# A change to a kernel

A Trainium2 kernel in raw Bass. Each change is traced through the code before it is run; then its result is given, and at the end why.

## The inputs

From the reference program:

~~~python
D_MODEL = 2048
BATCH = 1
SEQ = 512
DEPTH = 1
DEC_BATCH = 8
DEC_SEQ = 1
PAST_LEN = 2048
PAGE_SIZE = 128
N_HEADS = 16
N_KV_HEADS = 2
HEAD_DIM = 64
GROUP = N_HEADS // N_KV_HEADS
ATTN_WIDTH = N_HEADS * HEAD_DIM
KV_WIDTH = N_KV_HEADS * HEAD_DIM
WINDOW = 128
BLOCK = WINDOW
ROPE_THETA = 10000.0
CONV_WIDTH = D_MODEL // 2
CONV_K = 3
D_FF = 5632
PLE_DIM = 256
RMS_EPS = 1e-6
IN_COLS = ATTN_WIDTH + 2 * KV_WIDTH + 3 * CONV_WIDTH + 2 * D_MODEL
kernel_name = "hybrid_swa_sink_shortconv_convffn_step"
_drawn_inputs = setup_inputs
def setup_inputs(seed: int = 0) -> dict:
    key = jax.random.key(seed)
    ks = jax.random.split(key, 26)
    f32 = jnp.float32
    def nrm(k, shape, scale=1.0):
        return jax.random.normal(k, shape, f32) * scale
    def gain(k):
        return 1.0 + 0.05 * jax.random.normal(k, (DEPTH, D_MODEL), f32)
    return {
        "x_prompt": nrm(ks[0], (BATCH, SEQ, D_MODEL)),
        "x_sample": nrm(ks[1], (DEC_BATCH, DEC_SEQ, D_MODEL)),
        "state_attn_k": nrm(ks[2], (DEPTH, DEC_BATCH, WINDOW, N_KV_HEADS, HEAD_DIM)),
        "state_attn_v": nrm(ks[3], (DEPTH, DEC_BATCH, WINDOW, N_KV_HEADS, HEAD_DIM)),
        "state_conv": nrm(ks[4], (DEPTH, DEC_BATCH, CONV_K - 1, CONV_WIDTH)),
        "state_ffn_conv": nrm(ks[5], (DEPTH, DEC_BATCH, CONV_K - 1, D_FF)),
        "p_prompt": nrm(ks[6], (DEPTH, BATCH, SEQ, PLE_DIM)),
        "p_sample": nrm(ks[7], (DEPTH, DEC_BATCH, DEC_SEQ, PLE_DIM)),
        "norm_mix_pre": gain(ks[8]),
        "norm_mix_post": gain(ks[9]),
        "norm_ffn_pre": gain(ks[10]),
        "norm_ffn_post": gain(ks[11]),
        "w_in": nrm(ks[12], (DEPTH, D_MODEL, IN_COLS), D_MODEL ** -0.5),
        "attn_sinks": nrm(ks[13], (DEPTH, N_HEADS), 0.5),
        "conv_w": nrm(ks[14], (DEPTH, CONV_K, CONV_WIDTH), CONV_K ** -0.5),
        "w_attn_branch": nrm(ks[15], (DEPTH, ATTN_WIDTH, D_MODEL), ATTN_WIDTH ** -0.5),
        "w_conv_branch": nrm(ks[16], (DEPTH, CONV_WIDTH, D_MODEL), CONV_WIDTH ** -0.5),
        "b_gate": nrm(ks[17], (DEPTH, 2, D_MODEL), 0.02),
        "w_o": nrm(ks[18], (DEPTH, D_MODEL, D_MODEL), D_MODEL ** -0.5),
        "w_ffn_up": nrm(ks[19], (DEPTH, D_MODEL, 2 * D_FF), D_MODEL ** -0.5),
        "ffn_conv_w": nrm(ks[20], (DEPTH, CONV_K, D_FF), CONV_K ** -0.5),
        "ffn_conv_b": nrm(ks[21], (DEPTH, D_FF), 0.02),
        "w_ffn_down": nrm(ks[22], (DEPTH, D_FF, D_MODEL), D_FF ** -0.5),
        "w_ple": nrm(ks[23], (DEPTH, PLE_DIM, D_MODEL), PLE_DIM ** -0.5),
        "w_ple_gate": nrm(ks[24], (DEPTH, D_MODEL, D_MODEL), D_MODEL ** -0.5),
    }
def setup_inputs(seed=0):
    import zlib
    import numpy as np
    out = dict(_drawn_inputs(seed))
    spreads = {}
    factors = {'attn_sinks': 8.0, 'b_gate': 8.0, 'ffn_conv_b': 5.062}
    for name, (base, spread) in spreads.items():
        noise = np.random.default_rng([zlib.crc32(name.encode()), seed]).standard_normal(out[name].shape)
        drawn = base * np.exp(spread * noise) if base else spread * noise
        out[name] = __import__('jax').numpy.asarray(drawn.astype(out[name].dtype))
    for name, factor in factors.items():
        out[name] = (out[name] * factor).astype(out[name].dtype)
    return out
~~~

## The kernel

This version passes the check below. Parts that the changes do not touch are left out, as marked.

~~~python
from contextlib import ExitStack
import concourse.bass as bass
from concourse import mybir
import numpy as np
P = 128
D = 2048
KD = D // P
TP, TS = 512, 8
T = TP + TS
HALF = T // 2
HD, NH, NKV, GRP = 64, 16, 2, 8
KA = NH * HD // P
FF = 5632
KF = FF // P
PLE = 256
KP = PLE // P
BLK = 128
# ... lines 18 to 20 left out
KH = 8
U_Q, U_CONV, U_SIG = 2, 6, 18
U_O, N_O = 32, KD // 2
U_UP = U_O + KD // 2
U_DOWN = U_UP + KF
DOWN_NK = (8, 8, 6)
U_GATE = U_DOWN + 8 * 3
U_END = U_GATE + KD // 2
SETS = ((0, U_O, 8), (U_O, 8, 8), (U_UP, KF, 8),
        (U_DOWN, 8, 8), (U_DOWN + 8, 8, 8), (U_DOWN + 16, 8, 6), (U_GATE, 8, 8))
NBR = 2 * KD
BR_H = 14 * U_O
PLE_H = 14 * U_UP + 2 * NBR
NPH = 8
R_BR = U_O + 1
R_PLE = R_BR + NBR // 4 + KD // 2
NR = R_PLE + 1 + U_END - U_UP
def kind(u):
    return "g" if u < U_Q or u >= U_SIG else "q" if u < U_CONV else "CuB"[(u - U_CONV) % 3]
def gate_of(u):
    return u if u < U_Q else u - U_SIG + U_Q
ATT = {U_CONV + 7: 0, U_CONV + 10: 1, **{U_SIG + n: n + 2 for n in range(14)}}
LAST = max(ATT)
TURN = {u + 1: n for u, n in ATT.items() if u != LAST}
STORING = [u for u in range(U_O) if kind(u) in "qgB"]
def stores_before(u):
    return sum(w < u and w % 2 == u % 2 for w in STORING)
def h_of(u, j, h=0):
    return 14 * u + 2 * j + h + (2 * NBR if u >= U_O else 0) + (NPH if u >= U_UP else 0)
def r_of(u):
    return u + 1 + (NBR // 4 if u >= U_O else 0) + (1 if u >= U_UP else 0)
# ... lines 52 to 59 left out
def build(nc, sstream, x_in, p_in, chan_in, sinkp_in, sinks_in, cstate_in, fstate_in,
# ... lines 61 to 64 left out
    with ExitStack() as ctx:
# ... lines 66 to 145 left out
        a_st = [sub(f"a_st{i}", [P, 2, BLK]) for i in range(2)]
# ... lines 147 to 196 left out
        pair = [ctx.enter_context(nc.psum_tensor(f"pair{i}", [P, 2, 512], f32)) for i in range(4)]
        bank = [pair[2][:, 0, :], pair[2][:, 1, :], pair[3][:, 0, :], pair[3][:, 1, :]]
# ... lines 199 to 202 left out
        def set_of(u):
            return max(s for s, (u0, _, _) in enumerate(SETS) if u >= u0)
        def is_first(u):
            return u == SETS[set_of(u)][0]
        def is_last(u):
# ... lines 208 to 221 stand in the diff
        def used_by(n):
            u, j, h = SPLIT[n]
            if u == "br":
                return BR_H + 2 * j + h
            return PLE_H + j if u == "ple" else h_of(u, j, h)
        def split_src(n):
            u, j, h = SPLIT[n]
# ... lines 229 to 242 left out
        HOLDS = [("11", "12", t2, "21", "4", b22, "6")
                 for t2, b22 in (("E", "A"), ("E", "A"), ("E", "A"), ("A", "E"), ("E", "A"),
                                 ("A", "E"), ("A", "E"))]
        S_GATE = len(SETS) - 1
        def halves(s, h):
            kh = SETS[s][2] // 2
            return slice(h * kh, (h + 1) * kh)
        def raw_of(s, j):
            if s == S_GATE and j in (0, 3, 5):
# ... lines 252 to 254 left out
        def b12_of(s):
            return y_sb[:, 0:KH, HALF:T] if s == S_GATE else slot_raw["12"]
        def lo_of(s, j):
            return slot_lo[HOLDS[s][j]]
        def slot_free(eng, s, j):
            if s == 1:
                eng.wait_ge(v_used, BR_H + 2 * NBR)
            elif s:
                before = HOLDS[s - 1].index(HOLDS[s][j])
                eng.wait_ge(v_used, h_of(SETS[s][0] - 1, before, 1) + 1)
# ... lines 265 to 318 left out
        pv_ready = sem("pv_ready")
        a_rdy = sem("a_rdy")
        a_stored = [sem(f"a_stored{i}") for i in range(2)]
# ... lines 322 to 335 left out
        v_lo_rdy = sem("v_lo_rdy")
        v_used = sem("v_used")
# ... lines 338 to 342 left out
        o_rdy = sem("o_rdy")
# ... lines 344 to 379 left out
        def _(sp):
            def load(r, parts=(2, 0, 1, 3)):
                nk = DOWN_NK[2] if r_of(U_DOWN + 16) <= r < r_of(U_GATE) else KH
                for q in parts:
                    if r - 2 == 0:
                        sp.wait_ge(kv_used, (8, 16, 8, 16)[q])
                    elif R_BR <= r - 2 < R_BR + NBR // 4:
                        sp.wait_ge(v_lo_rdy, s_of("br", 4 * (r - 2 - R_BR) + q, 1) + 1)
                    elif r - 2 == R_PLE:
# ... lines 389 to 395 stand in the diff
                    sp.dma_start(s_raw[r % 2][q][:, 0:nk * P], sstream[r, q, :, 0:nk * P])\
                      .then_inc(s_rdy[r % 2][q], 16)
            def x_rows(k0, k1):
# ... lines 399 to 421 left out
            def h_store(u):
                if u < 0 or kind(u) in "Cu":
                    return
                if kind(u) == "q":
                    sp.wait_ge(rope_done, 2 * (u - U_Q) + 2)
                    dram = q_scr[:, 2 * (u - U_Q):2 * (u - U_Q) + 2, :]
# ... lines 428 to 443 left out
            for u in range(U_O - 1):
                h_store(u - 1)
                load(r_of(u) + 2)
            u = U_O - 1
# ... lines 448 to 450 left out
            sp.wait_ge(v_used, h_of(u, 1, 1) + 1)
# ... lines 452 to 457 left out
            sp.wait_ge(v_used, h_of(u, 6, 1) + 1)
            for i in range(2):
                sp.wait_ge(a_stored[i], 16 * 8)
                sp.wait_ge(h_stored[i], 16 * stores_before(U_O + i))
# ... lines 462 to 469 left out
            def product_done(u, j):
                sp.wait_ge(v_used, h_of(u, j, 1) + 1)
            PIECES = (("11", 0, 0), ("12", 0, 1), ("21", 1, 0), ("22", 1, 1))
            def x_piece(u, dram, n, slot):
                name, upper, half = PIECES[n]
                product_done(u, HOLDS[set_of(u)].index(slot))
                sp.dma_start(slot_raw[slot], dram[:, upper * KH:(upper + 1) * KH,
                                                  half * HALF:(half + 1) * HALF])\
                  .then_inc(x_ld[n], 16)
            def f_piece(u, c, n):
                s, nk = c + 3, DOWN_NK[c]
                name, upper, half = PIECES[n]
                slot = HOLDS[s][5] if name == "22" else name
                product_done(u, HOLDS[s - 1].index(slot))
                k0 = 16 * c + upper * nk
                sp.dma_start(slot_raw[slot][:, 0:nk, :], f_scr[half, :, k0:k0 + nk, :])\
# ... lines 486 to 493 left out
            for u in range(U_O, U_O + 7):
# ... lines 495 to 537 left out
            for c in range(3):
# ... lines 539 to 545 left out
                else:
                    for i in range(4):
                        sp.wait_ge(x_stored[i], 16)
                    for n, slot in ((0, "11"), (1, "12"), (3, "A"), (2, "21")):
                        x_piece(u, x_scr, n, slot)
                load(r_of(u) + 2)
            def gate_in(i):
# ... lines 553 to 559 stand in the diff
                    sp.wait_ge(gated, 2 * i - 2)
                sp.dma_start((pl_sb[i % 2] if i else pl_first)[:, :, :], ple_scr[:, 2 * i:2 * i + 2, :])\
                  .then_inc(pl_in[i % 2], 16)
                if i >= 3:
# ... lines 564 to 579 left out
            load(r_of(U_GATE) + 2)
# ... lines 581 to 583 left out
            for i in range(1, 8):
                u = U_GATE + i
                if u + 2 < U_END:
# ... lines 587 to 596 left out
        def _(pe):
# ... lines 598 to 619 left out
            def rotate(r):
                u = U_Q + r // 2
# ... lines 622 to 634 left out
            def v_turn():
                for b in range(NB):
                    pe.transpose(bank[2][:, b * P:(b + 1) * P], vT_sb[:, b * P:(b + 1) * P],
                                 ident[:, :])
                pe.transpose(bank[3][0:TS, 0:P], vT_sb[:, TP:T], ident[:, :]).then_inc(v_turned, 1)
            def sample_scores():
# ... lines 641 to 644 left out
                for g in range(NKV):
                    for n in range(TS):
                        r = 32 * (2 * g + n % 2)
                        mm = pe.matmul(bank[2 * g][r:r + GRP, (n // 2) * P:(n // 2 + 1) * P],
# ... lines 649 to 651 left out
            def sample_turn():
                pe.wait_ge(ss_prob, 1)
                for n in range(TS // 2):
                    mm = pe.transpose(bank[1][:, n * SR:(n + 1) * SR], ss_sb[:, n, :],
                                      ident[0:SR, 0:SR])
                mm.then_inc(ss_turned, 1)
            def sample_values():
                pe.wait_ge(ss_copied, 1)
                for g in range(NKV):
                    for n in range(TS):
                        r = 32 * (2 * g + n % 2)
                        mm = pe.matmul(bank[0][HD * g:HD * g + HD, n * TS:(n + 1) * TS],
# ... lines 664 to 666 left out
            def scores(n):
# ... lines 668 to 673 left out
                for g in range(NKV):
                    for v in range(2):
                        mm = pe.matmul(bank[g][:, v * 256:(v + 1) * 256],
# ... lines 677 to 680 left out
            def turn(n):
                pe.wait_ge(prob_ready, n + 1)
                if n:
                    pe.wait_ge(a_rdy, n)
                for g in range(NKV):
                    for j in range(2):
                        for v in range(2):
                            mm = pe.transpose(bank[2 + g][:, j * 256 + v * P:j * 256 + (v + 1) * P],
                                              s_sb[:, 2 * g + v, j * P:(j + 1) * P], ident[:, :])
                    mm.then_inc(pT_ready, 1)
            def values(n):
                blk = n // 4
                pe.wait_ge(pT_out, 2 * n + 2)
                for g in range(NKV):
                    for j in range(2):
                        mm = pe.matmul(bank[2][HD * g:HD * g + HD, 0:256],
                                       v_tok[:, blk + j, HD * g:HD * g + HD],
                                       pT_sb[:, 2 * g + j, :], start=(j == 0), stop=(j == 1))
                mm.then_inc(pv_ready, 1)
            def between(u):
                if u - 1 in range(U_Q, U_CONV):
                    r = 2 * (u - 1 - U_Q)
# ... lines 703 to 710 left out
                if u in TURN or u in ATT:
                    here[-1] = lambda: (turn(TURN[u]) if u in TURN else None,
                                        scores(ATT[u]) if u in ATT else None)
                if u in TURN:
                    here[2] = lambda: values(TURN[u])
                if u == LAST:
                    here[4] = lambda: turn(ATT[u])
                    here[5] = lambda: values(ATT[u])
                return here
            banks = [(0, 0), (0, 1), (1, 0), (1, 1)]
            def bank_of(j, parity):
                a, b = banks[(parity, 3, parity, 2, parity, 3, parity)[j]]
                return pair[a][:, b, 0:HALF]
            def banks_free(u, j, parity):
                if j == 0 and not (isinstance(u, int) and u < 2):
                    pe.wait_ge(c21_out, u - 1)
                if j == 1 and not (isinstance(u, int) and u == 0):
                    pe.wait_ge(c12_out, u)
                if j == 2:
                    pe.wait_ge(r1_out, u + 1)
                if j == 3 and not (isinstance(u, int) and u == 0):
                    pe.wait_ge(c11_out, u)
                if j == 4:
                    pe.wait_ge(r2_out, u + 1)
                if j == 5:
# ... lines 736 to 748 stand in the diff
                            pe.wait_ge(s_rdy[r % 2][{0: 0, 3: 1, 6: 3}[j]], need)
                        else:
                            pe.wait_ge({1: s1_done, 2: s2_done, 4: s3_done, 5: s4_done}[j],
                                       2 * u + h + 1)
                        if j in (1, 2, 4, 6):
                            pe.wait_ge({1: t1_done, 2: t2_done, 4: t3_done, 6: t4_done}[j],
                                       2 * s + h + 1)
                        elif 3 <= s <= 5:
                            pe.wait_ge(f_in[{0: 0, 3: 2, 5: 3}[j]], 16 * (s - 2))
# ... lines 758 to 784 stand in the diff
                                mm = pe.matmul(out, wt[:, slot, kk * P:kk * P + P], r[:, k, :],
                                               start=j in (0, 1, 3) and k == 0 and n == 0,
                                               stop=k == nk - 1 and n == 2,
                                               skip_group_check=True)
                        mm.then_inc(v_used, 1)
                    if j in also:
                        also[j]()
# ... lines 792 to 801 stand in the diff
                    mm = pe.matmul(pair[2][:, h, 0:HALF], ones[:, :], sq_acc[:, h, :],
                                   start=True, stop=True)
                mm.then_inc(sum_ready, 1)
            def ple_tile(t):
# ... lines 806 to 816 left out
                if t % 2 == 0:
                    pe.wait_ge(v_lo_rdy, PLE_S + i + 1)
# ... lines 819 to 825 left out
                mm.then_inc(v_used if t % 2 else ple_done, 1)
            first_unit(0)
            for u in range(1, U_O):
                unit(0, u, u % 2, between(u))
            def branch_step(m, p, n):
                if isinstance(m, int) and m == 0:
                    pe.wait_ge(m_ready, 16)
                elif isinstance(m, int) and m == 1:
                    pe.wait_ge(a_rdy, 16)
# ... lines 835 to 838 left out
                for h in range(2):
                    pe.wait_ge(v_lo_rdy, 2 * m + (BR_S + h + 1))
                    slot = (BR_S + 2 * p + h) % 4
                    for kk in range(4):
                        k = 4 * h + kk
                        if isinstance(m, int) and m == 0:
                            pe.wait_ge(br_rdy, k + 1)
                        for i, (wt, r) in enumerate(((v_hi, br_hi[n]), (v_hi, br_lo[n]),
                                                     (v_lo, br_hi[n]))):
                            for half in range(2):
                                mm = pe.matmul(pair[2 + p][:, half, 0:HALF],
                                               wt[:, slot, kk * P:kk * P + P],
                                               r[:, k, half * HALF:(half + 1) * HALF],
                                               start=k == 0 and i == 0, stop=k == KA - 1 and i == 2)
                    mm.then_inc(v_used, 1)
# ... lines 854 to 861 left out
            units(1)
# ... lines 863 to 880 left out
            for s in range(2, S_GATE + 1):
                if s == S_GATE:
                    half_sum(2 + 4 * N_O + 4 * 8)
                units(s)
        @block.scalar
        def _(act):
# ... lines 887 to 893 left out
            for k in range(KD):
                act.wait_ge(x_part[[a <= k < b for a, b in X_PARTS].index(True)], 32)
# ... lines 896 to 899 left out
                nc.scalar.activation(x_tile(k), x_tile(k), ACT.Copy,
# ... lines 901 to 904 left out
            def v_high(n):
                if n >= len(SPLIT):
                    return
                if n >= 4:
                    act.wait_ge(v_used, used_by(n - 4) + 1)
                u, j, h = SPLIT[n]
                r, q, src = split_src(n)
                if q is None:
                    act.wait_ge({1: s1_done, 2: s2_done, 4: s3_done, 5: s4_done}[j], 2 * u + h + 1)
                else:
                    act.wait_ge(s_rdy[r % 2][q], 16 * (r // 2 + 1))
                width = src.shape[1]
                nc.scalar.activation(v_hi[:, n % 4, 0:width], src, ACT.Copy).then_inc(v_hi_rdy, 1)
            def o_high(s, j):
                u0 = SETS[s][0]
                if s == 1 and j <= 4:
                    act.wait_ge(v_used, BR_H + (NBR if j < 4 else 2 * NBR))
                elif s == 2 and j == 0:
                    act.wait_ge(v_used, PLE_H + NPH)
                elif s:
                    act.wait_ge(v_used, h_of(u0 - 1, j, 1) + 1)
# ... lines 926 to 929 left out
                if s == S_GATE and j == 6:
                    act.wait_ge(y_stored[0], 32)
                for h in range(2):
# ... lines 933 to 936 left out
                    else:
                        act.wait_ge((h_rdy, merged_ready, h2_rdy, None, None, None, xn_rdy)[s],
                                    (KD if s == S_GATE else 0) + (4 * h + 4 if j == 0 else KH + 4 * h + 4))
                    nc.scalar.activation(o_hi[j][:, halves(s, h), :], raw_of(s, j)[:, halves(s, h), :],
                                         ACT.Copy).then_inc(o_hi_rdy, 1)
            def copied(u, j, dst, done):
                act.wait_ge(v_used, h_of(u, j, 1) + 1)
                a, b = ((0, u % 2), (1, 1), (0, u % 2))[j]
                nc.scalar.activation(dst, pair[a][:, b, 0:HALF], ACT.Copy).then_inc(done, 1)
            def first_unit(s, evac):
                u = SETS[s][0]
                nxt = s_of(u + 1, 0)
                o_high(s, 0)
                evac(u, 0)
                evac(u, 3)
                o_high(s, 1)
                evac(u, 5)
                o_high(s, 2)
                o_high(s, 3)
                o_high(s, 4)
                v_high(nxt)
                v_high(nxt + 1)
                o_high(s, 5)
                evac(u, 9)
                evac(u, 11)
                v_high(nxt + 2)
                v_high(nxt + 3)
# ... lines 964 to 971 stand in the diff
            def by(s, evac, first=None, last=14):
                u0, n, _ = SETS[s]
                first_unit(s, first or evac)
                for u in range(u0 + 1, u0 + n):
                    unit(u, evac, 16 if u == U_O - 1 else 18 if u == U_UP - 1 else 14 if u == u0 + n - 1 else 18)
            def sq_count(u, m):
                return 4 * (u - U_O) + m if u < U_UP else 1 + 4 * N_O + 4 * (u - U_DOWN - 16) + m
            def y_square(u, m):
# ... lines 980 to 982 left out
                i = (u - U_O) if u < U_UP else (u - U_DOWN - 16)
# ... lines 984 to 988 left out
            def y_evac(squares, copies):
                def evac(u, i):
                    n = (u - U_O) if u < U_UP else (u - U_DOWN) % 8
# ... lines 992 to 994 left out
                    if copies and i == (0 if is_first(u) else 1):
# ... lines 996 to 1000 left out
                    if squares:
# ... lines 1002 to 1005 left out
                        if i == 0 and not is_first(u):
                            y_square(u - 1, 2)
                        if i == 2 and not is_first(u):
                            y_square(u - 1, 3)
                return evac
            def p_high():
                act.wait_ge(p_ready, 16)
                for k in range(KP):
                    nc.scalar.activation(p_hi[:, k, :], p_raw[:, k, :], ACT.Copy).then_inc(p_split_hi, 1)
# ... lines 1015 to 1033 left out
            def turned(n):
                for g in range(NKV):
                    act.wait_ge(pT_ready, 2 * n + g + 1)
                    if n:
                        act.wait_ge(pv_ready, n)
# ... lines 1039 to 1044 stand in the diff
                    if m:
                        act.wait_ge(b_rdy, 2 * m - 1 + n)
                    c = C_CONVW + 2 * KA + 2 * m + n
                    nc.scalar.activation(cv[n][:, 0:TP], d_h[(U_CONV + 3 * m + 1) % 2][:, n, 0:TP],
                                         ACT.Copy, scale=chan[:, c:c + 1]).then_inc(cv_tap, 1)
            def sample_scaled():
                act.wait_ge(ss_ready, 2)
                act.wait_ge(pool_set, 4)
                for r in (64, 96):
                    nc.scalar.activation(ss_sb[r:r + GRP, :, :],
                                         bank[2][r:r + GRP, :].rearrange("p (n s) -> p n s", n=TS // 2),
                                         ACT.Copy, scale=SCALE).then_inc(ss_scaled, 1)
# ... lines 1057 to 1061 left out
            def h_evac(u, i):
# ... lines 1063 to 1065 left out
                if i == (0 if is_first(u) else 1):
# ... lines 1067 to 1080 left out
                    conv_first((u - U_CONV) // 3)
                if u == U_CONV + 3 and i == 4:
                    sample_scaled()
                if u == U_CONV + 3 and i == 7:
# ... lines 1085 to 1094 stand in the diff
                if n:
                    act.wait_ge(v_used, h_of(U_O - 1, 6, 1) + 1)
                nc.scalar.activation(br_hi[n][:, k, :], br_raw[n][:, k, :], ACT.Copy)\
                  .then_inc(br_hi_rdy, 1)
            for k in range(KA):
                if k == 0:
                    act.wait_ge(v_used, h_of(U_O - 1, 3, 1) + 1)
                br_high(0, k)
            v_high(BR_S + 2)
            v_high(BR_S + 3)
            sigmoid_g(U_O - 1, 0)
            sigmoid_g(U_O - 1, 1)
            warm(ACT.Sqrt, 2)
            for m in range(NBR):
                if m + 2 < NBR:
                    v_high(BR_S + 2 * m + 4)
                    v_high(BR_S + 2 * m + 5)
# ... lines 1112 to 1116 left out
            def ple_evac(t):
                if t % 2 == 0:
                    act.wait_ge(ple_done, t // 2 + 1)
                else:
                    act.wait_ge(v_used, PLE_H + t // 2 + 1)
                if t < 4:
                    act.wait_ge(v_used, h_of(U_UP - 1, 6, 1) + 1)
                nc.scalar.activation(two(ple_sb[:, t, :]), both((3, 1, 0)[t % 3]), ACT.Copy)\
                  .then_inc(ple_free, 1)
            def square_x(n):
# ... lines 1127 to 1129 left out
                if n == 0:
                    act.wait_ge(v_used, h_of(U_UP - 1, 5, 1) + 1)
                nc.scalar.activation(sq_x[n % 4][:, :], y_sb[:, n, :], ACT.Square)\
                  .then_inc(xsq_ready, 1)
            for t in range(6):
                ple_evac(t)
                if t % 2 and t < 4:
                    v_high(PLE_S + 4 + t // 2)
            root(1)
            v_high(PLE_S + 6)
            for n in range(KD):
# ... lines 1141 to 1143 left out
                if n == 7:
                    v_high(PLE_S + 7)
# ... lines 1146 to 1158 left out
            def tap(t):
# ... lines 1160 to 1162 left out
                nc.scalar.activation(fcv[:, 0:TP], fzb[t % 2][:, 0:TP], ACT.Copy,
                                     scale=chan[:, C_FCONVW + t:C_FCONVW + t + 1]).then_inc(conv_tap, 1)
            def up_evac(u, i):
# ... lines 1166 to 1169 left out
                if i == (0 if is_first(u) else 1):
# ... lines 1171 to 1196 left out
            y_square(U_GATE - 1, 2)
            y_square(U_GATE - 1, 3)
            root(3)
            warm(ACT.Sigmoid, 5)
            def d_of(u):
                return d_first if u == U_GATE else d_sb[u % 2]
# ... lines 1203 to 1207 left out
            def gate_evac(u, i):
                g = u - U_GATE
# ... lines 1210 to 1214 left out
                if i == (0 if is_first(u) else 1):
                    if g == 0:
                        act.wait_ge(v_used, h_of(u - 1, 6, 1) + 1)
                    if g == 1:
                        act.wait_ge(x2_stored[0], 16)
                        act.wait_ge(o_rdy, 14 * S_GATE + 2)
                        act.wait_ge(t3_done, 2 * S_GATE + 2)
# ... lines 1222 to 1230 left out
            by(S_GATE, gate_evac)
            sigmoid(U_END - 1, 0)
            sigmoid(U_END - 1, 1)
        @block.vector
        def _(dve):
# ... lines 1236 to 1264 left out
            def states():
                dve.wait_ge(tab_ready, 16 * 8)
                for nb, wcol, state, dst in ((KA, C_CONVW, cst_sb, cs_s), (KF, C_FCONVW, fst_sb, fs_s)):
                    if nb == KF:
                        dve.wait_ge(state_done, 1)
                    for j, o_ in ((0, dst), (1, cst_tmp)):
                        st.done(dve.tensor_tensor(
                            o_[:, 0:nb, :], state[:, :, :, j],
                            chan[:, wcol + nb * j:wcol + nb * (j + 1)].unsqueeze(2)
                            .to_broadcast([P, nb, TS]), ALU.mult))
                    st.wait()
                    dve.tensor_tensor(dst[:, 0:nb, :], dst[:, 0:nb, :], cst_tmp[:, 0:nb, :],
                                      ALU.add).then_inc(state_done, 1)
            def kv_evac(n):
                dve.wait_ge(kv_used, KD)
                dve.tensor_tensor(two((k_in, vT_sb)[n][:, :]), both(2 + n), two(rstd[:, :]), ALU.mult)\
                   .then_inc(kv_out, 1)
# ... lines 1282 to 1289 left out
            def cosine(r):
                src = d_h[(U_Q + r // 2) % 2][:, r % 2, :] if r < KA else k_in[:, :]
                dve.wait_ge(rope_rot, r + 1)
                dve.tensor_tensor(src, src, cos[:, :], ALU.mult).then_inc(rope_cos, 1)
            def turn_q(r):
                src = d_h[(U_Q + r // 2) % 2][:, r % 2, :] if r < KA else k_in[:, :]
# ... lines 1296 to 1299 left out
            def q_sample(r):
                dve.wait_ge(rope_done, r + 1)
                dve.tensor_copy(q_s[:, r, :], d_h[(U_Q + r // 2) % 2][:, r % 2, TP:T]).then_inc(qs_rdy, 1)
            def v_tokens():
                dve.wait_ge(v_turned, 1)
                dve.tensor_copy(v_tok[:, 1:NB + 1, :], bank[2].rearrange("p (b s) -> p b s", b=NB))\
                   .then_inc(v_stored, 1)
                dve.tensor_copy(v_new[:, :], bank[3][0:TS, 0:P]).then_inc(v_stored, 1)
# ... lines 1308 to 1313 left out
            def sample_max():
                dve.wait_ge(ss_ready, 1)
                dve.wait_ge(pool_set, 4)
                for r in (0, 32):
                    st.done(dve.tensor_scalar(ss_sb[r:r + GRP, :, :],
                                              bank[0][r:r + GRP, :].rearrange("p (n s) -> p n s", n=TS // 2),
# ... lines 1320 to 1340 left out
            def sample_turned():
                dve.wait_ge(ss_turned, 1)
                dve.tensor_copy(pTs_sb[:, :, :],
                                bank[1][:, 0:TS // 2 * SR].rearrange("p (a b) -> p a b", a=TS // 2))\
                   .then_inc(ss_copied, 1)
            def sample_out():
                dve.wait_ge(ss_out, 1)
                dve.tensor_copy(as_st[:, :, :],
                                bank[0][:, 0:TS * GRP].rearrange("p (n t) -> p t n", n=TS))\
                   .then_inc(as_rdy, 1)
            def masked(n, g):
# ... lines 1352 to 1356 left out
                for v in range(2):
                    h = 2 * g + v
                    ins = dve.tensor_tensor_reduce(
                        s_sb[:, h, :], bank[g][:, v * 256:(v + 1) * 256], mask_blk[:, :],
# ... lines 1361 to 1372 left out
            def probabilities(n):
# ... lines 1374 to 1376 left out
                st.wait()
                st.done(dve.reciprocal(small[:, 5, 0:4], small[:, 3, 0:4]))
                st.wait()
# ... lines 1380 to 1391 stand in the diff
                u = U_CONV + 3 * m + 1
                for e in ((c11_out, c12_out), (c22_out, c21_out))[n]:
                    dve.wait_ge(e, u + 1)
# ... lines 1395 to 1425 left out
            def v_low(n):
                if n >= len(SPLIT):
                    return
                dve.wait_ge(v_hi_rdy, n + 1)
                src = split_src(n)[2]
                width = src.shape[1]
                dve.tensor_tensor(v_lo[:, n % 4, 0:width], src, v_hi[:, n % 4, 0:width].bitcast(f32),
                                  ALU.subtract).then_inc(v_lo_rdy, 1)
# ... lines 1434 to 1439 left out
            def s1(u, h):
                if u >= U_END:
                    return
                loaded(u, 2, 3)
                if u:
                    last = h if nk_of(u) == nk_of(u - 1) else 1
                    if is_first(u - 1):
                        dve.wait_ge(v_used, h_of(u - 1, 1, last) + 1)
                dve.tensor_tensor(w_src(u, 1, h), quarter(u, 2, h), quarter(u, 3, h), ALU.add)\
                   .then_inc(s1_done, 1)
            def s3(u, h):
                if u >= U_END:
                    return
                loaded(u, 0)
                dve.tensor_tensor(quarter(u, 2, h), quarter(u, 0, h), quarter(u, 2, h), ALU.subtract)\
                   .then_inc(s3_done, 1)
            def s2(u, h):
                if u >= U_END:
                    return
                if is_first(u):
                    dve.wait_ge(v_used, h_of(u, 0, h) + 1)
# ... lines 1461 to 1463 left out
            def s4(u, h):
                loaded(u, 1)
                if is_first(u):
                    dve.wait_ge(v_used, h_of(u, 3, h) + 1)
                dve.wait_ge(s2_done, 2 * u + h + 1)
                dve.tensor_tensor(quarter(u, 1, h), quarter(u, 1, h), quarter(u, 0, h), ALU.subtract)\
                   .then_inc(s4_done, 1)
# ... lines 1471 to 1499 left out
                dve.tensor_tensor(raw_of(s, 6)[:, k, :], raw_of(s, 3)[:, k, :], raw_of(s, 2)[:, k, :],
                                  ALU.subtract).then_inc(t4_done, 1)
            def o_low(s, j):
# ... lines 1503 to 1509 stand in the diff
                                      o_hi[j][:, k, :].bitcast(f32), ALU.subtract).then_inc(o_rdy, 1)
            def both_halves(f, *a):
                f(*a, 0)
                f(*a, 1)
            def produced(u, j):
                dve.wait_ge(v_used, h_of(u, j, 1) + 1)
# ... lines 1516 to 1518 left out
            def first_unit(s, evac):
                u = SETS[s][0]
                nxt = s_of(u + 1, 0)
                if s not in (0, 1, 2):
                    both_halves(t1, s)
                both_halves(t2, s)
                evac(u, 0)
                both_halves(s2, u)
                evac(u, 1)
                both_halves(t3, s)
                evac(u, 2)
                o_low(s, 0)
                o_low(s, 1)
                evac(u, 5)
                evac(u, 7)
                both_halves(s4, u)
                both_halves(t4, s)
                both_halves(s1, u + 1)
                both_halves(s3, u + 1)
                evac(u, 9)
                o_low(s, 2)
                v_low(nxt)
                v_low(nxt + 1)
                both_halves(s2, u + 1)
                evac(u, 11)
                v_low(nxt + 2)
                v_low(nxt + 3)
                evac(u, 13)
            def unit(u, evac, last):
                n = s_of(u, 0)
                ahead = 16 if u == U_O - 1 else 14 if last and u != U_UP - 1 else 18
# ... lines 1550 to 1559 stand in the diff
                        s1(u + 1, i - 8)
                    if i in (10, 11) and u not in (U_O - 1, U_UP - 1):
                        s3(u + 1, i - 10)
                    if i in (12, 13) and not last:
                        s2(u + 1, i - 12)
                    if i != 9:
                        evac(u, i)
            def by(s, evac, first=None):
                u0, n, _ = SETS[s]
                first_unit(s, first or evac)
                for u in range(u0 + 1, u0 + n):
                    unit(u, evac, u == u0 + n - 1)
# ... lines 1572 to 1584 left out
            def sq_count(u, m):
                return 4 * (u - U_O) + m if u < U_UP else 4 * N_O + 4 * (u - U_DOWN - 16) + m
# ... lines 1587 to 1593 left out
            def y_evac(adds, squares=False):
                def evac(u, i):
                    n = (u - U_O) if u < U_UP else (u - U_DOWN) % 8
# ... lines 1597 to 1601 left out
                    if adds and i == (2 if is_first(u) else 3):
# ... lines 1603 to 1608 left out
                    if squares:
                        if i == 1 and not is_first(u):
                            add_square(u - 1, 2)
                        if i == 3 and not is_first(u):
# ... lines 1613 to 1629 left out
            def h_evac(u, i):
                d, k = d_h[u % 2], kind(u)
                if U_Q < u <= U_CONV:
                    r = 2 * (u - 1 - U_Q)
# ... lines 1634 to 1640 left out
                        sine(r + 1)
                        cosine(r + 1)
                    if i == 6:
                        turn_q(r + 1)
# ... lines 1645 to 1657 stand in the diff
                    if i == 6:
                        sine(KA)
                        cosine(KA)
                        turn_q(KA)
# ... lines 1662 to 1689 left out
                if u in ATT:
                    if i in (0, 1):
                        masked(ATT[u], i)
                    if i == 2:
# ... lines 1694 to 1703 stand in the diff
                        br_low(0, row)
                if i == 13:
                    produced(u, 6)
                    dve.tensor_copy(d[:, 1, 0:HALF], x_bank(u)).then_inc(c21_out, 1)
# ... lines 1708 to 1712 left out
            both_halves(s1, 0)
            for k in range(KH, KD):
                h_row(k)
            both_halves(s3, 0)
            dve.wait_ge(h_rdy, KD)
            by(0, h_evac)
            def branch(m):
                dve.wait_ge(v_used, BR_H + 2 * m + 2)
# ... lines 1721 to 1723 left out
                if m < KD:
                    if m == 0:
                        dve.wait_ge(v_used, h_of(U_O - 1, 6, 1) + 1)
# ... lines 1727 to 1733 left out
            v_low(BR_S + 2)
            v_low(BR_S + 3)
            for m in range(NBR):
                branch(m)
                if m + 2 < NBR:
                    v_low(BR_S + 2 * m + 4)
                    v_low(BR_S + 2 * m + 5)
# ... lines 1741 to 1745 left out
                if m == NBR - 2:
                    both_halves(s1, U_O)
                    both_halves(s3, U_O)
# ... lines 1749 to 1774 left out
            v_low(PLE_S + 4)
            invert(1)
            v_low(PLE_S + 5)
            dve.wait_ge(rstd_ready, 2)
            new_x(C_MIXPOST, 0, {3: lambda: v_low(PLE_S + 6), 10: lambda: v_low(PLE_S + 7)})
            both_halves(s1, U_UP)
            invert(2)
            both_halves(s3, U_UP)
# ... lines 1783 to 1850 left out
            add_square(U_GATE - 1, 2)
            add_square(U_GATE - 1, 3)
# ... lines 1853 to 1856 left out
            def d_of(u):
                return d_first if u == U_GATE else d_sb[u % 2]
            def gate_mul(u, n):
                i = u - U_GATE
# ... lines 1861 to 1864 left out
            def gate_add(u, n):
                i = u - U_GATE
# ... lines 1867 to 1872 left out
            def gate_evac(u, i):
                d = d_of(u)
                if u > U_GATE:
# ... lines 1876 to 1883 left out
            by(S_GATE, gate_evac)
# ... lines 1885 to 1888 left out
        def _(pool):
# ... lines 1890 to 1919 left out
            for n in range(16):
# ... lines 1921 to 1926 left out
                pool.wait_ge(a_rdy, n + 1)
                blk, w = n // 4, n % 4
                pool.dma_start(a_scr[:, 2 * w:2 * w + 2, blk * BLK:(blk + 1) * BLK],
                               a_st[n % 2][:, :, :]).then_inc(a_stored[n % 2], 16)
# ... lines 1931 to 1936 left out
def kernel(**inputs):
# ... lines 1938 to 1947 left out
    def quads(w1, w2, k1, k2):
        nk, nt = len(k1), w1.shape[1] // P
# ... lines 1950 to 1971 left out
    for c, nk in enumerate(DOWN_NK):
# ... lines 1973 to 2046 left out
~~~

## The check

Each version is built for the chip and then run in the instruction-level simulator with its race detector on. The run must end, and the outputs must be finite and agree with the reference within bounds. A version can fail by a data race, a semaphore race, a deadlock, NaN or inf, wrong values, a read of memory that it has not written, or a refusal by the build. The simulator fills memory that was never written with NaN and refuses most reads of bytes that still belong to an earlier tile. The race detector takes semaphore waits and drains, with what follows from them, as order. Queue order serves between TensorE's matmuls and transposes, except in the row-tile case below; on another engine it does not order a compute instruction's write after an earlier compute instruction's read, whatever the distance. It also counts as data races, when nothing orders them, two engines on one PSUM bank and 32-partition quadrant, reads included; two matmuls from different row tiles of one tiling mode into one bank and quadrant; and two Pool instructions in which different Q7 cores both read or both write the same 16 partitions, the cores being counted from each operand's start partition. A wait on an engine's compute instruction covers its earlier compute instructions. Most reads of SBUF or PSUM bytes last written under another tensor's name are refused, padding included.

## Change 1, to the kernel above

~~~diff
--- before.py
+++ after.py
@@ -208,14 +208,21 @@
             return u == U_END - 1 or is_first(u + 1)
         def nk_of(u):
             return SETS[set_of(u)][2]
-        SPLIT = [(u, j, h) for u in range(1, U_O) for j in range(7) for h in range(2)]
+        def is_second(u):
+            return u > 0 and is_first(u - 1)
+        def in_fp32(u, j):
+            return is_first(u) or is_second(u) and j in ((4, 6) if u > U_GATE else (5, 6))
+        def low_order(s):
+            return (0, 1, 2, 3, 5, 4, 6) if s == len(SETS) - 1 else (0, 1, 2, 3, 4, 5, 6)
+        def split_of(units):
+            return [(u, j, h) for u in units for j in range(7) if not in_fp32(u, j) for h in range(2)]
+        SPLIT = split_of(range(U_O))
         BR_S = len(SPLIT)
         SPLIT += [("br", m, h) for m in range(NBR) for h in range(2)]
-        SPLIT += [(u, j, h) for u in range(U_O + 1, U_UP) for j in range(7) for h in range(2)]
+        SPLIT += split_of(range(U_O, U_UP))
         PLE_S = len(SPLIT)
         SPLIT += [("ple", i, 0) for i in range(NPH)]
-        SPLIT += [(u, j, h) for u in range(U_UP, U_END) if not is_first(u)
-                  for j in range(7) for h in range(2)]
+        SPLIT += split_of(range(U_UP, U_END))
         place = {x: n for n, x in enumerate(SPLIT)}
         def s_of(u, j, h=0):
             return place[u, j, h]
@@ -389,7 +396,7 @@
                         sp.wait_ge(v_lo_rdy, PLE_S + 2 * q + 2)
                     elif r >= 2:
                         w, j = unit_of(r - 2), (5, 5, 4, 6)[q]
-                        if is_first(w):
+                        if in_fp32(w, j):
                             sp.wait_ge(v_used, h_of(w, j, 1) + 1)
                         else:
                             sp.wait_ge(v_lo_rdy, s_of(w, j, 1) + 1)
@@ -553,7 +560,7 @@
                 if i == 0:
                     sp.wait_ge(v_used, h_of(U_GATE - 1, 6, 1) + 1)
                 if i == 1:
-                    sp.wait_ge(o_rdy, 14 * S_GATE + 2 * 5 + 2)
+                    sp.wait_ge(o_rdy, 14 * S_GATE + 2 * low_order(S_GATE).index(5) + 2)
                     for c in range(4):
                         sp.wait_ge(x2_stored[c], 16)
                 if i >= 3:
@@ -736,13 +743,13 @@
                     pe.wait_ge(r5_out, u + 1)
                 if j == 6:
                     pe.wait_ge(c22_out, u + 1)
-            def first_unit(s):
-                u, _, nk = SETS[s]
+            def raw_product(s, u, j, parity):
+                nk = SETS[s][2]
                 kh, r = nk // 2, r_of(u)
                 need = 16 * (r // 2 + 1)
-                for j in range(7):
-                    banks_free(u, j, 0)
-                    out = bank_of(j, 0)
+                if True:
+                    banks_free(u, j, parity)
+                    out = bank_of(j, parity)
                     src = raw_of(s, j)
                     for h in range(2):
                         if j in (0, 3, 6):
@@ -758,27 +765,38 @@
                         w = w_src(u, j, h)
                         for kk in range(kh):
                             k = h * kh + kk
-                            if j in (0, 3, 5) and s in (0, 1, 2, S_GATE):
+                            if is_first(u) and j in (0, 3, 5) and s in (0, 1, 2, S_GATE):
                                 b = (h_rdy, merged_ready, h2_rdy, None, None, None, xn_rdy)[s]
                                 pe.wait_ge(b, (KD if s == S_GATE else 0) + (k if j == 0 else KH + k) + 1)
                             mm = pe.matmul(out, w[:, kk * P:kk * P + P], src[:, k, :],
                                            start=j in (0, 1, 3) and k == 0, stop=k == nk - 1,
                                            skip_group_check=True)
                         mm.then_inc(v_used, 1)
+            def first_unit(s):
+                for j in range(7):
+                    raw_product(s, SETS[s][0], j, 0)
             def unit(s, u, parity, also={}):
                 u0, _, nk = SETS[s]
                 kh = nk // 2
-                late = s_of(u0 + 1, 0) - 14 * (u0 + 1)
+                second = isinstance(u, int) and u == u0 + 1
+                late = s_of(u0 + 2, 0) - 14 * (u0 + 2)
                 if -1 in also:
                     also[-1]()
                 for j in range(7):
+                    if second and in_fp32(u, j):
+                        raw_product(s, u, j, parity)
+                        continue
                     banks_free(u, j, parity)
                     out = bank_of(j, parity)
                     hi, lo = o_hi[j], lo_of(s, j)
                     for h in range(2):
-                        pe.wait_ge(o_rdy, 14 * s + 2 * j + h + 1)
-                        pe.wait_ge(v_lo_rdy, 14 * u + (2 * j + h + late + 1))
-                        slot = (14 * parity + 2 * j + h + late) % 4
+                        pe.wait_ge(o_rdy, 14 * s + 2 * low_order(s).index(j) + h + 1)
+                        if second:
+                            pe.wait_ge(v_lo_rdy, s_of(u, j, h) + 1)
+                            slot = s_of(u, j, h) % 4
+                        else:
+                            pe.wait_ge(v_lo_rdy, 14 * u + (2 * j + h + late + 1))
+                            slot = (14 * parity + 2 * j + h + late) % 4
                         for kk in range(kh):
                             k = h * kh + kk
                             for n, (wt, r) in enumerate(((v_hi, hi), (v_hi, lo), (v_lo, hi))):
@@ -792,10 +810,10 @@
             def units(s):
                 u0, n, _ = SETS[s]
                 first_unit(s)
+                unit(s, u0 + 1, 1)
                 with pe.Fori(0, n // 2 - 1) as c:
-                    unit(s, 2 * c + (u0 + 1), 1)
                     unit(s, 2 * c + (u0 + 2), 0)
-                unit(s, u0 + n - 1, 1)
+                    unit(s, 2 * c + (u0 + 3), 1)
             def half_sum(count):
                 pe.wait_ge(sq_h_added, count)
                 for h in range(2):
@@ -964,8 +982,8 @@
             def unit(u, evac, ahead=14):
                 n = s_of(u, 0)
                 for i in range(14):
-                    if i + 4 < ahead:
-                        v_high(n + i + 4)
+                    if (u, i // 2, i % 2) in place and s_of(u, i // 2, i % 2) + 4 < n + ahead:
+                        v_high(s_of(u, i // 2, i % 2) + 4)
                     if is_first(u - 1) and i == (6 if u > U_GATE else 0):
                         o_high(set_of(u), 6)
                     evac(u, i)
@@ -1039,6 +1057,13 @@
                     nc.scalar.activation(pT_sb[:, 2 * g:2 * g + 2, :],
                                          bank[2 + g].rearrange("p (j s) -> p j s", j=2),
                                          ACT.Copy).then_inc(pT_out, 1)
+            def attention_out(n):
+                act.wait_ge(pv_ready, n + 1)
+                if n >= 2:
+                    act.wait_ge(a_stored[n % 2], 16 * (n // 2))
+                nc.scalar.activation(a_st[n % 2][:, :, :],
+                                     bank[2][:, 0:256].rearrange("p (v s) -> p v s", v=2),
+                                     ACT.Copy).then_inc(a_rdy, 1)
             def conv_first(m):
                 for n in range(2):
                     act.wait_ge(z_rdy, 2 * m + n + 1)
@@ -1085,10 +1110,14 @@
                     sample_exp()
                 if u in TURN and i == 1:
                     turned(TURN[u])
+                if u in TURN and i == 7:
+                    attention_out(TURN[u])
                 if u in ATT and i == 3:
                     exponentials(ATT[u])
                 if u == LAST and i == 10:
                     turned(ATT[u])
+                if u == LAST and i == 12:
+                    attention_out(ATT[u])
             by(0, h_evac)
             def br_high(n, k):
                 act.wait_ge(br_in[k // 2], 16 * n + 16)
@@ -1380,12 +1409,6 @@
                 dve.tensor_tensor(s_sb[:, :, :], s_sb[:, :, :],
                                   small[:, 5, 0:4].unsqueeze(2).to_broadcast([P, 4, 2 * BLK]),
                                   ALU.mult).then_inc(prob_ready, 1)
-            def attention_out(n):
-                dve.wait_ge(pv_ready, n + 1)
-                if n >= 2:
-                    dve.wait_ge(a_stored[n % 2], 16 * (n // 2))
-                dve.tensor_copy(a_st[n % 2][:, :, :], bank[2][:, 0:256].rearrange("p (v s) -> p v s", v=2))\
-                   .then_inc(a_rdy, 1)
             def z_of(m):
                 return d_h[(U_CONV + 3 * m + 1) % 2]
             def conv_z(m, n):
@@ -1503,7 +1526,8 @@
                 if s == S_GATE and j == 5:
                     slot_free(dve, s, 5)
                 for h in range(2):
-                    dve.wait_ge(v_used, h_of(SETS[s][0], j, h) + 1)
+                    u = SETS[s][0]
+                    dve.wait_ge(v_used, h_of(u + 1 if in_fp32(u + 1, j) else u, j, h) + 1)
                     dve.wait_ge(o_hi_rdy, 14 * s + 2 * j + h + 1)
                     k = halves(s, h)
                     dve.tensor_tensor(lo_of(s, j)[:, k, :], raw_of(s, j)[:, k, :],
@@ -1550,10 +1574,12 @@
                 for i in range(14):
                     if i == 9:
                         evac(u, i)
-                    if i + 4 < ahead:
-                        v_low(n + i + 4)
-                    if is_first(u - 1) and i in (0, 3, 5, 8):
-                        o_low(set_of(u), {0: 3, 3: 4, 5: 5, 8: 6}[i])
+                    if (u, i // 2, i % 2) in place and s_of(u, i // 2, i % 2) + 4 < n + ahead:
+                        v_low(s_of(u, i // 2, i % 2) + 4)
+                    if is_second(u) and i in (0, 3):
+                        o_low(set_of(u), low_order(set_of(u))[3 + i // 3])
+                    if u and is_second(u - 1) and i in (1, 3):
+                        o_low(set_of(u), low_order(set_of(u))[5 + i // 3])
                     if i in (4, 5):
                         s4(u, i - 4)
                     if i in (8, 9) and u not in (U_O - 1, U_UP - 1):
@@ -1645,13 +1671,10 @@
                     if i == 8:
                         q_sample(r)
                         q_sample(r + 1)
-                if u == U_Q:
-                    if i == 2:
-                        kv_evac(0)
-                    if i == 3:
-                        kv_evac(1)
-                    if i == 6:
-                        states()
+                if u == U_Q and i in (5, 6):
+                    kv_evac(i - 5)
+                if u == 1 and i == 6:
+                    states()
                 if u == U_CONV + 1:
                     if i == 3:
                         v_tokens()
@@ -1694,10 +1717,6 @@
                         shifts(ATT[u])
                     if i == 6:
                         probabilities(ATT[u])
-                if u in TURN and i == 7:
-                    attention_out(TURN[u])
-                if u == LAST and i == 12:
-                    attention_out(ATT[u])
                 sums(u, i, d[:, 0, 0:HALF], d[:, 0, HALF:T], d[:, 1, HALF:T])
                 if u == U_O - 1 and i == 12:
                     for row in range(KA):
~~~

### Trace

1. Hunks in order.
- Hunk 1: `SPLIT` now drops `in_fp32` products, namely all of a first unit, and j 5,6 (j 4,6 in the gate set) of a second unit. `low_order` is new. All `s_of` numbers shift, so the `v_hi`/`v_lo` slots (n % 4) and the `v_hi_rdy`/`v_lo_rdy` counts shift too.
- Hunk 2: `load` on SP waits on `v_used` for an fp32 product of a second unit.
- Hunk 3: the `o_rdy` count in `gate_in(1)` follows `low_order`.
- Hunks 4-5: TensorE `raw_product` takes a parity. A second unit uses it for its fp32 products and `s_of` directly for the rest, and `late` is measured from u0+2.
- Hunk 6: `units` peels u0+1 out of the loop.
- Hunk 7: ScalarE `unit` issues `v_high` four places ahead of each split product of its own unit.
- Hunks 8-9, 10 and 13: `attention_out` (bank[2] to `a_st`, `a_rdy`) moves from VectorE to ScalarE.
- Hunk 11: `o_low` waits on the second unit for its fp32 products.
- Hunk 12: VectorE `unit` issues `v_low` four places ahead, and the `o_low` calls move.
- Hunk 14: `kv_evac` moves to i 5,6 of unit 2, and `states` to i 6 of unit 1.

2. Numbering. For set 0, unit 0 is first and gives no entries. Unit 1 is second, and `j in ((4, 6) if u > U_GATE else (5, 6))` drops 5 and 6, leaving j 0..4 by two halves: entries 0..9. Unit 2 starts at 10: `SPLIT[10]` = (2,0,0), 11 = (2,0,1), 12 = (2,1,0), 13 = (2,1,1). Units 2..31 give 420 more, so `BR_S` is 430, the 64 branch entries end at 493, and `s_of(33,0)` is 494.

3. Do TensorE's counts agree with that? For set 0, `late = s_of(2,0) - 28` = -18. Unit 2, j 0, h 0 waits for 28 - 18 + 1 = 11, which is entry 10 plus one, and its slot is (-18) % 4 = 2 = 10 % 4. For set 1, `s_of(34,0)` is 504 and `late` is 504 - 476 = 28. Unit 39 at j 6, h 1 waits for 546 + 13 + 28 + 1 = 588, and its entry is 504 + 5·14 + 13 = 587. All set starts are even (0, 32, 40, 84, 92, 100, 108), so 14·parity stands for 14·u modulo 4. These agree.

4. Does the peeled loop cover every unit? With n = 8, c runs 0..2, giving u0+2..u0+7. With n = 44, c runs 0..20, and the last unit is u0+43. Parities are 1, then 0 and 1 in turn. `v_used` still gets one increment per half, since `raw_product` ends each half with `mm.then_inc(v_used, 1)`, so `h_of` stands.

5. Is the raw path legal in a second unit? `raw_product` is reached only with integer u, since `second` tests `isinstance(u, int)`. It uses the same bank through `bank_of(j, parity)`, and its per-row input waits are skipped because `is_first(u)` is false. For unit 1 every j of unit 0 has been issued earlier by TensorE, j 0, 3 and 5 with those waits. No fault appears here.

6. SP's refill for the stream slots: `w, j = unit_of(r - 2), (5, 5, 4, 6)[q]`. For w = 1, quarters 0, 1 and 3 use j 5, 5, 6, which are fp32, so `v_used` is awaited. Quarter 2 uses j 4 and `s_of(1,4,1)` = 9 exists. No missing dictionary key arises.

7. `v_high` and `v_low` in unit 1, with n = `s_of(1,0)` = 0 and ahead 18 on both engines. (VectorE: `last` is false. ScalarE: `by` passes 18.) The new guard is `s_of(u, i // 2, i % 2) + 4 < n + ahead`.
- i = 0: (1,0,0) is entry 0, so entry 4 = (1,2,0) is issued.
- i = 5: entry 9 = (1,4,1).
- i = 6: entry 10 = (2,0,0). i = 7: entry 11 = (2,0,1).
- i = 8: (1,4,0) is entry 8, so entry 12 = (2,1,0).
- i = 9: entry 13 = (2,1,1). i = 10..13 are not in `place`.
The look-ahead therefore reaches the next unit's j = 1 at i = 8. For an ordinary unit of 14 entries it reaches j = 1 of the next at i = 12.

8. What does entry 12 need? Product j = 1 reads a VectorE-made sum: TensorE's own raw path waits on `{1: s1_done, ...}` for j 1, against `{0: 0, 3: 1, 6: 3}` for stream quarters. `v_high` has the matching line `act.wait_ge({1: s1_done, ...}[j], 2 * u + h + 1)`, so ScalarE at u = 2, h = 0 waits for `s1_done` >= 5. `split_src` is left out, but the j-to-semaphore tables print which products are sums.

9. Who raises `s1_done` to 5? `both_halves(s1, 0)` gives 2, and `both_halves(s1, u + 1)` in `first_unit` gives 4. The fifth is `s1(2, 0)`, issued in VectorE's `unit(1)` by `if i in (8, 9) and u not in (U_O - 1, U_UP - 1): s1(u + 1, i - 8)`.

10. Does VectorE reach that line? In the body of i = 8 the order is: `v_low(s_of(...) + 4)` first, then the `o_low` tests, then `s4`, then `s1`. `v_low(12)` begins with `dve.wait_ge(v_hi_rdy, n + 1)`, that is `v_hi_rdy` >= 13. The thirteenth increment of `v_hi_rdy` is ScalarE's `v_high(12)`, which is waiting for `s1_done` >= 5. VectorE stands before `s1(2, 0)`, and ScalarE stands before entry 12. VectorE and ScalarE are strict FIFO queues per the Trainium skill's PSUM page, so neither later instruction can overtake its wait. The cycle is closed and independent of timing.

11. Could another increment break it? `s1_done` is raised only in `s1`, and the printed calls before this point cover units 0 and 1 only. The old rule `if i + 4 < ahead: v_low(n + i + 4)` put the next unit's j = 1 at i = 12, four steps after `s1`. The short second unit removes that margin: it has 10 entries, so the next j = 1 moves up to i = 8.

12. Remaining places. The gate set's second unit drops j 4 and 6, so its entry n + 8 belongs to j 5 at i = 10. Its look-ahead to n + 12 comes at i = 10, after `s1` at i = 8, so no cycle arises there. The other sets' second units have the pattern of unit 1.

13. `attention_out` on ScalarE: bank[2] into `a_st` carries its `pv_ready` and `a_stored` waits across. ScalarE may read PSUM and write SBUF. `turn` still waits on `a_rdy`. `kv_evac` at i 5,6 of unit 2 and `o_low` 5,6 in unit 2 both come after the stop. `states` at i 6 of unit 1 comes before it and keeps its `tab_ready` wait. No earlier certain fault shows.

14. Weighing: the cycle in unit 1 at i = 8 is certain on every schedule and falls early in the first set. Nothing printed gives a refusal by the build or a race before it. The forecast is that the run stops, with VectorE on `v_hi_rdy` and ScalarE on `s1_done`, and TensorE then starved of unit 2's j = 1 operand.

Verdict before the run: it deadlocks (chance of passing: 4 in 100).

### Result

The version deadlocked.

~~~text
DeadlockException: Deadlock detected!
simulate(): machine quiescent with 8 timeline(s) still parked — deadlock:
  Core 0: DVE waits for ACT, ACT waits for DVE.
  The program has branches, so an instruction said to be still to come may never run.
  Core 0: DVE is stuck at I-20537 (TensorTensor, kernel.py:1455): v_hi_rdy (Sem190) is 12 and must be >= 13. ACT I-13707 (Activation, kernel.py:935) would add 1, but ACT is stuck at it; 1557 more instructions would add to it.
  Core 0: ACT is stuck at I-13707 (Activation, kernel.py:935): s1_done (Sem186) is 4 and must be >= 5. DVE I-20540 (TensorTensor, kernel.py:1471) would add 1, but comes 2 instructions after I-20537, where DVE is stuck; 227 more instructions would add to it.
  Core 0: PL is stuck at I-29459 (Memset, kernel.py:1914): kv_out (Sem116) is 0 and must be >= 2. DVE I-20593 (TensorTensor, kernel.py:1309) would add 1, but comes 33 instructions after I-20537, where DVE is stuck; 1 more instruction would add to it.
  Core 0: SP is stuck at I-227 (DMACopy, kernel.py:403): v_used (Sem192) is 26 and must be >= 28. PE I-2001 (Matmult, kernel.py:771) would add 1, but comes 4 instructions after I-1997, where PE is stuck; 777 more instructions would add to it.
  Core 0: PE is stuck at I-1997 (EventSemaphore, just before kernel.py:771): c22_out (Sem205) is 1 and must be >= 2. DVE I-20543 (TensorTensor, kernel.py:1606) would add 1, but comes 4 instructions after I-20537, where DVE is stuck; 114 more instructions would add to it.
~~~

## Trying a fix

Steps 8 to 10 found it: DVE's `v_low(12)` needs `v_hi_rdy` 13 (12 reached), and ACT's `v_high(12)` needs `s1_done` 5 (4 reached) from the later `s1(2, 0)`. Entry 13 repeats this at i = 9, so both halves of `s1` must come first.

~~~diff
--- before.py
+++ after.py
@@ -1573,4 +1573,6 @@
                 ahead = 16 if u == U_O - 1 else 14 if last and u != U_UP - 1 else 18
                 for i in range(14):
+                    if i == 8 and u not in (U_O - 1, U_UP - 1):
+                        both_halves(s1, u + 1)
                     if i == 9:
                         evac(u, i)
@@ -1583,6 +1585,4 @@
                     if i in (4, 5):
                         s4(u, i - 4)
-                    if i in (8, 9) and u not in (U_O - 1, U_UP - 1):
-                        s1(u + 1, i - 8)
                     if i in (10, 11) and u not in (U_O - 1, U_UP - 1):
                         s3(u + 1, i - 10)
~~~

Both sums now precede the look-ahead to entries 12 and 13, so neither engine waits on the other's later step. The sum buffer should be free: `v_low` at i = 7 follows `v_high`, which waited for `v_used` of product 3, beyond product 1. The count of `s1_done` is unchanged. A race hidden behind the stop remains possible, from the moved `attention_out`, `kv_evac` or `o_low`; a pass is more likely than not. Chance of passing: 70 in 100.

The patched version deadlocked.

~~~text
DeadlockException: Deadlock detected!
simulate(): machine quiescent with 7 timeline(s) still parked — deadlock:
  Core 0: DVE waits for ACT, ACT waits for DVE.
  The program has branches, so an instruction said to be still to come may never run.
  Core 0: DVE is stuck at I-28980 (TensorTensor, kernel.py:1455): v_hi_rdy (Sem190) is 1484 and must be >= 1485. ACT I-19967 (Activation, kernel.py:935) would add 1, but ACT is stuck at it; 85 more instructions would add to it.
  Core 0: ACT is stuck at I-19967 (Activation, kernel.py:935): s4_done (Sem189) is 218 and must be >= 219. DVE I-28983 (TensorTensor, kernel.py:1492) would add 1, but comes 2 instructions after I-28980, where DVE is stuck; 13 more instructions would add to it.
[cut]
~~~

### A second try, on top of the first

The first fault is gone; another instance of it, beyond the first patch, shows. `s4_done` must reach 2·109 + 0 + 1 = 219, so ACT waits for `s4(109, 0)` in the gate set's second unit. That unit drops j 4, so product j 5 is its entry 8 rather than 10, and the look-ahead requests it at i = 4, from entry 4. DVE runs `v_low` first, needing `v_hi_rdy` 1485; ACT's `v_high`, the increment that would give it, waits for the `s4` two instructions behind DVE's wait. Step 12 placed entry n + 8 at i = 10, the product's own place, not the look-ahead's. Entry n + 9 repeats this at i = 5. The repair tried here puts each half of `s4` before that step's `v_low`, keeping its step.

~~~diff
--- before.py
+++ after.py
@@ -1573,4 +1573,6 @@
                 ahead = 16 if u == U_O - 1 else 14 if last and u != U_UP - 1 else 18
                 for i in range(14):
+                    if i in (4, 5):
+                        s4(u, i - 4)
                     if i == 8 and u not in (U_O - 1, U_UP - 1):
                         both_halves(s1, u + 1)
@@ -1583,6 +1585,4 @@
                     if u and is_second(u - 1) and i in (1, 3):
                         o_low(set_of(u), low_order(set_of(u))[5 + i // 3])
-                    if i in (4, 5):
-                        s4(u, i - 4)
                     if i in (10, 11) and u not in (U_O - 1, U_UP - 1):
                         s3(u + 1, i - 10)
~~~

With `s4` ahead of `v_low` at i = 4 and 5, ACT's wait for 219 and the next for 220 are met before DVE waits on ACT. Product 3's entries were split at i = 2 and 3, before `s4` overwrites their quarter, and no count changes. The risks are a lost ordering for that overwrite in ordinary units, if the displaced `v_low` supplied it, and a late race in the gate set. A pass is likelier than not. Chance of passing: 74 in 100.

The patched version passed the check.

The pass confirms that both stops are gone (the patched version was not run on a chip). The patch cures the order, drops no wait and keeps the change's hunks. It gives up some freedom in every unit that VectorE's `unit` runs, not only in second units: each `s4` now stands before that step's `v_low`, and, outside units `U_O - 1` and `U_UP - 1`, both halves of the next unit's `s1` stand before any `v_low` of i = 8. A condition on `is_second(u)` could confine this. The moved `attention_out`, `kv_evac` and `states` were not tested alone. The first try's "neither engine waits on the other's later step" held for entries 12 and 13 but not for product j 5 of the gate set's second unit, as the second run showed. Both tries rest on `w_src`, `quarter` and `loaded`, which are left out, for the free sum buffer and the overwritten quarter; only the pass supports those points.

## Why change 1 failed

Rule: a wait must not stand in an in-order queue before the instruction on which its release depends. The Trainium skill's PSUM page states that ScalarE and VectorE queues are strict FIFO; the waits come from the code. A chip would hang too (not run).

Before the change every split unit had 14 entries. `v_low(n + i + 4)` reached the next unit's j = 1 at i = 12, four trips after `s1`, and the unit's own j = 5 at i = 6, two trips after `s4`.

The second fault adds that an entry dropped within the look-ahead of four places before another product in the same unit also brings the request for that product to an earlier trip, so the margin to a producer within the unit has to be recounted too.

The trace in hindsight. The forecast of a deadlock was right, and steps 7 to 10 decided it.

Step 12 is false for the gate set: "so no cycle arises there". It checked the look-ahead to the next unit's j = 1, which is indeed safe, but not the look-ahead to the unit's own j = 5, which is issued at i = 4 and 5. The second run stopped there.

Step 14 is false: "TensorE then starved of unit 2's j = 1 operand". TensorE is stuck on `c22_out` >= 2, the `banks_free` wait of j 6 in unit 1; `v_used` is 26, that is 14 for unit 0 and 12 for j 0 to 5 of unit 1.

Step 1 is false in "Hunks 8-9, 10 and 13" and "Hunk 14: `kv_evac`": the diff's thirteenth hunk moves `kv_evac` and `states`, and its fourteenth removes the `attention_out` calls. Step 1's "All `s_of` numbers shift" is also false: j 0 to 4 of unit 1 keep entries 0 to 9.

Step 8 inferred the operand of j = 1 with `split_src` left out; the stuck ScalarE wait on `s1_done` settles it.

To carry over. When entries are removed from a numbered list that a fixed look-ahead walks, recompute at which trip each engine reaches every later entry, in the same unit as well as in the next, and check that, where the producer of such an operand shares an in-order queue with a call that waits for it, directly or through another engine, the producer is issued first.
